# A change to a kernel

A Trainium2 kernel in Tile for eight cores. Each change is traced through the code before it is run; then its result is given, and at the end why.

## The inputs

From the reference program:

~~~python
D_MODEL = 1024
BATCH = 1
SEQ = 256
DEPTH = 2
MEM_LEN = 256
CONV_WIDTH = 256
CONV_K = 3
RET_HEADS = 4
RET_QK_DIM = 64
RET_V_DIM = 128
RET_CHUNK = 128
RET_QK = RET_HEADS * RET_QK_DIM
RET_V = RET_HEADS * RET_V_DIM
ROPE_BASE = 10000.0
SG_GROUPS = 4
SG_GROUP_DIM = 64
SG_WIDTH = SG_GROUPS * SG_GROUP_DIM
SG_CHUNK = 128
N_BRANCH = 3
XA_HEADS = 4
XA_HEAD_DIM = D_MODEL // XA_HEADS
D_FF = -(-8 * D_MODEL // (3 * 256)) * 256
EPS = 1e-6
IN_WIDTHS = (CONV_WIDTH, CONV_WIDTH, CONV_WIDTH,
             RET_QK, RET_QK, RET_V, RET_V,
             2 * SG_WIDTH,
             N_BRANCH * D_MODEL)
IN_COLS = int(sum(IN_WIDTHS))
IN_SPLITS = [int(s) for s in np.cumsum(IN_WIDTHS)[:-1]]
kernel_name = "hybrid_conv_retention_sgu_xattn_block"
_drawn_inputs = setup_float32
def setup_float32(seed: int = 0) -> dict:
    key = jax.random.key(0)
    ks = jax.random.split(key, 32)
    L = DEPTH
    f32 = jnp.float32
    def w(k, shape, fan_in):
        return jax.random.normal(k, shape, f32) * (fan_in ** -0.5)
    def gain(k, shape):
        return 1.0 + 0.02 * jax.random.normal(k, shape, f32)
    return {
        "x": jax.random.normal(ks[0], (BATCH, SEQ, D_MODEL), f32),
        "mem": jax.random.normal(ks[1], (BATCH, MEM_LEN, D_MODEL), f32),
        "norm_mix": gain(ks[2], (L, D_MODEL)),
        "w_in": w(ks[3], (L, D_MODEL, IN_COLS), D_MODEL),
        "conv_w": 0.5 * jax.random.normal(ks[4], (L, CONV_K, CONV_WIDTH), f32),
        "w_a_out": w(ks[5], (L, CONV_WIDTH, D_MODEL), CONV_WIDTH),
        "ret_gn": gain(ks[6], (L, RET_V)),
        "w_b_out": w(ks[7], (L, RET_V, D_MODEL), RET_V),
        "sg_ln": gain(ks[8], (L, SG_WIDTH)),
        "sg_w": w(ks[9], (L, SG_GROUPS, SG_CHUNK, SG_CHUNK), SG_CHUNK),
        "sg_b": 1.0 + 0.1 * jax.random.normal(ks[10], (L, SG_GROUPS, SG_CHUNK), f32),
        "w_c_out": w(ks[11], (L, SG_WIDTH, D_MODEL), SG_WIDTH),
        "w_o": w(ks[12], (L, D_MODEL, D_MODEL), D_MODEL),
        "norm_xa": gain(ks[13], (L, D_MODEL)),
        "norm_mem": gain(ks[14], (L, D_MODEL)),
        "xa_q": w(ks[15], (L, D_MODEL, D_MODEL), D_MODEL),
        "xa_k": w(ks[16], (L, D_MODEL, D_MODEL), D_MODEL),
        "xa_v": w(ks[17], (L, D_MODEL, D_MODEL), D_MODEL),
        "xa_o": w(ks[18], (L, D_MODEL, D_MODEL), D_MODEL),
        "norm_ffn": gain(ks[19], (L, D_MODEL)),
        "w1": w(ks[20], (L, D_MODEL, D_FF), D_MODEL),
        "w3": w(ks[21], (L, D_MODEL, D_FF), D_MODEL),
        "w2": w(ks[22], (L, D_FF, D_MODEL), D_FF),
        "final_norm": gain(ks[23], (D_MODEL,)),
    }
def setup_float32(seed=0):
    import zlib
    import numpy as np
    out = dict(_drawn_inputs(seed))
    spreads = {}
    factors = {'ret_gn': 6.311,
     'sg_ln': 8.0,
     'norm_xa': 8.0,
     'norm_mem': 8.0,
     'norm_ffn': 3.065,
     'final_norm': 2.906}
    for name, (base, spread) in spreads.items():
        noise = np.random.default_rng([zlib.crc32(name.encode()), seed]).standard_normal(out[name].shape)
        drawn = base * np.exp(spread * noise) if base else spread * noise
        out[name] = __import__('jax').numpy.asarray(drawn.astype(out[name].dtype))
    for name, factor in factors.items():
        out[name] = (out[name] * factor).astype(out[name].dtype)
    return out
def setup_inputs():
    return {k: jnp.asarray(v).astype(jnp.bfloat16) for k, v in setup_float32(0).items()}
~~~

## The kernel

This version passes the check below. Parts that the changes do not touch are left out, as marked.

~~~python
import numpy as np
import concourse.bass as bass
from concourse import mybir
F32 = mybir.dt.float32
BF = mybir.dt.bfloat16
FP = mybir.dt.float16
ACT = mybir.ActivationFunctionType
ALU = mybir.AluOpType
AX = mybir.AxisListType
ET = mybir.EngineType
EPS = 1e-6
ALL = ("core_a", "core_b", "hbm")
HEAD = ("core_a", "core_b")
def input_shard_spec():
    return {
        "conv_w": (None, None, ALL),
        "w_a_out": (None, None, ALL),
        "ret_gn": (None, HEAD),
        "w_b_out": (None, None, ALL),
        "sg_ln": (None, HEAD),
        "sg_w": (None, HEAD, None, None),
        "sg_b": (None, HEAD, None),
# ... lines 23 to 55 left out
def kernel(tc, ins, outs):
    nc = tc.nc
    V, S, G, PE, Q = nc.vector, nc.scalar, nc.gpsimd, nc.tensor, nc.sync
# ... lines 59 to 62 left out
    GROUPS = [list(range(8))]
    SYNC = mybir.DependencyInfo(mybir.DependencyClass.Sync, mybir.DependencyReason.DATA)
    from contextlib import ExitStack
    with ExitStack() as es:
# ... lines 67 to 70 left out
        def T(shape, dt, name, tag=None, bufs=1):
            return tp.tile(shape, dt, name=name, tag=tag or name, bufs=bufs)
        def W(shape, dt, name, tag=None):
            return wp.tile(shape, dt, name=name, tag=tag or name)
        cnt = [0]
        def BK(i, dt=F32):
            cnt[0] += 1
            return cp.tile([128, 512 if dt == F32 else 1024], dt, name=f"k{i}_{cnt[0]}", tag=f"b{i}")
# ... lines 79 to 84 left out
        cvr = xp.tile([128, 2, 256], FP, name="cvr")
        sgr = xp.tile([64, 8, 128], FP, name="sgr")
        rtr = xp.tile([128, 8, 2, 128], FP, name="rtr")
        mgr = xp.tile([128, 2, 8, 2, 128], FP, name="mgr")
        vtr = [xp.tile([128, 8, 256], FP, name=f"vtr{i}") for i in range(2)]
        ptr = xp.tile([128, 8, 2, 128], FP, name="ptr")
        X2, X3, X4, FFR = (xp.tile([128, 2, 8, 128], FP, name=nm) for nm in ("X2", "X3", "X4", "FFR"))
# ... lines 92 to 118 left out
        def D(out, in_, lim=True):
            i = Q.dma_start(out=out, in_=in_)
            if lim and len(dmas) >= depth[0]:
                tc.add_manual_dep(i.ins, dmas[-depth[0]].ins.name, SYNC, reason="bounded number of loads in flight")
# ... lines 123 to 138 left out
        wA, wZ, wC, wG = {}, {}, {}, {}
        wa, wb, wc, wo_, wk, wq, wv, xo, w1, w3, w2 = ({} for _ in range(11))
# ... lines 141 to 143 left out
        def load_A(l):
            w = w_in(l)
            A = wA[l] = W([128, 8, 256], BF, f"wA{l}", "wA")
            for a in range(2):
                ks = slice(a * 4, a * 4 + 4)
                D(A[:, ks, 0:64], w[:, ks, bass.ds(768 + h2 * 32, 64)], l)
                D(A[:, ks, 64:128], w[:, ks, bass.ds(1024 + h2 * 32, 64)], l)
                D(A[:, ks, 128:256], w[:, ks, bass.ds(1280 + h2 * 64, 128)], l)
        def load_Z(l):
            w = w_in(l)
            Z = wZ[l] = W([128, 8, 448], BF, f"wZ{l}", "wZ")
# ... lines 155 to 159 left out
        def load_C(l):
            w = w_in(l)
            C = wC[l] = W([128, 8, 96], BF, f"wC{l}", "wC")
            for i in range(3):
                D(C[:, :, i * 32:(i + 1) * 32], w[:, :, bass.ds(i * 256 + pid_s * 32, 32)])
        def load_gates(l):
            w = w_in(l)
            t = wG[l] = W([128, 8, 3, 128], BF, f"wG{l}", "wG")
            for i in range(3):
                for a in range(2):
                    ks = slice(a * 4, a * 4 + 4)
                    D(t[:, ks, i], w[:, ks, bass.ds(2816 + i * 1024 + pid_s * 128, 128)])
# ... lines 172 to 194 left out
        def load_wo(l):
            ld(wo_, l, "wo_", [128, 8, 128], ins["w_o"][l].rearrange("(k p) c -> p k c", p=128), 2)
        def load_wk(l):
            ld(wk, l, "wk", [128, 8, 256], ins["xa_k"][l].rearrange("(p k) c -> p k c", k=8), 2)
        def load_wq(l):
            ld(wq, l, "wq", [128, 8, 256], ins["xa_q"][l].rearrange("(k p) c -> p k c", p=128), 2)
        def load_wv(l):
            ld(wv, l, "wv", [128, 8, 128], ins["xa_v"][l].rearrange("(p k) c -> p k c", k=8))
# ... lines 203 to 256 left out
        fbank = [6]
        def FB(dt=F32):
            fbank[0] = 13 - fbank[0]
            return BK(fbank[0], dt)
        def warm(n, w=256):
            if n:
                ps = FB()
                for _ in range(n):
                    PE.matmul(ps[:, 0:w], wz[:, 0:128], wz[:, 0:w], start=True, stop=True)
# ... lines 266 to 268 left out
        gT = W([128, 56], F32, "gT")
# ... lines 270 to 272 left out
        def split_gain(dst, src):
            V.tensor_scalar(dst[:, 1], src, 2097153.0, None, ALU.mult)
            V.tensor_tensor(dst[:, 0], dst[:, 1], src, ALU.subtract)
            V.tensor_tensor(dst[:, 0], dst[:, 1], dst[:, 0], ALU.subtract)
            V.tensor_tensor(dst[:, 1], src, dst[:, 0], ALU.subtract)
        gxs = W([128, 2, 8], F32, "gxs")
        gms = W([128, 2, 8], F32, "gms")
        split_gain(gxs, gT[:, 0:8])
        gfd = W([128, 8, 128], FP, "gfd")
        def gmix(l, k): return gT[:, l * 8 + k:l * 8 + k + 1]
        def gxa(l, k): return gT[:, 16 + l * 8 + k:16 + l * 8 + k + 1]
        def gffn(l, k): return gT[:, 32 + l * 8 + k:32 + l * 8 + k + 1]
        def gfin(k): return gT[:, 48 + k:48 + k + 1]
        def small_prep(l):
            r = small_raw[l]
            f = W([32, 3], F32, f"cvf{l}")
            V.tensor_copy(f[:], r["cvw"][:])
            t = cvd[l] = W([32, 3, 32], FP, f"cvd{l}")
            for i in range(3):
                V.tensor_scalar(t[:, i], idf[0:32, 0:32], f[:, i:i + 1], None, ALU.mult)
            for dct, nm in ((gnt, "gn"), (sgb, "sgb")):
                dct[l] = W([128, 1], F32, f"{nm}f{l}")
                V.tensor_copy(dct[l][:], r[nm][:])
            ps = BK(7, BF)
            PE.transpose(ps[:, 0:128], r["sgw"][:], idb)
            t = sgw[l] = W([128, 128], F32, f"wsT{l}")
            V.tensor_tensor(t[:], ps[:, 0:128], trilT, ALU.mult)
# ... lines 300 to 303 left out
        with tc.collective(replica_groups=GROUPS, shared_outs=[t[:] for t in shared], sems=len(keys)) as cc:
            sem = {k: cc.sems[i] for i, k in enumerate(keys)}
            def exch(nm, l, src, pat, a2a=False, sizes=None):
                dst = ex[nm, l]
                kw = {"rearrange" if a2a else "repeat": pat, "sizes": sizes}
                inc = cc.remote_dma_broadcast_einops(dst, src, remote_sem=sem[nm, l], **kw)
                cc.wait_inc(sem[nm, l], inc, acquire=[dst])
            fill_q = []
            def fill(n=1):
                for _ in range(min(n, len(fill_q))):
                    fill_q.pop(0)()
            mmT = {}
            tabs = {}
            def mem_sq(c):
                if c == 0:
                    tabs["mss"] = T([128, 2], F32, "mss")
                    tabs["mr"] = T([128, 2], F32, "mr")
                junk = T([128, 1024], BF, f"junkm{c}", tag="junkt")
                S.activation(junk[:], memn[:, c], ACT.Square, accum_out=tabs["mss"][:, c:c + 1])
                if c == 1:
                    rstd_of(tabs["mr"], tabs["mss"][:], 2, 1.0 / 1024, EPS, 0)
            def mem_spread():
                dm = T([128, 2, 128], F32, "dm", tag="dg")
                ps = FB()
                for c in range(2):
                    V.tensor_scalar(dm[:, c], idf[:], tabs["mr"][:, c:c + 1], None, ALU.mult)
                    PE.matmul(ps[:, c * 128:(c + 1) * 128], onef[:], dm[:, c], start=True, stop=True)
                Rm = tabs["Rm"] = W([128, 256], F32, "Rm")
                S.activation(Rm[:], ps[:, 0:256], ACT.Copy)
            def mm_gains():
                V.tensor_copy(gmT[:], gmr[:])
                split_gain(gms, gmT[:, 0])
            def mm_half(l, j):
                if j == 0:
                    mmT[l] = W([128, 2 - l, 8, 256], FP, f"mm{l}")
                ps = FB(BF)
                pv = ps[:].rearrange("p (k r) -> p k r", k=4)
                for k4 in range(4):
                    k = 4 * j + k4
                    for c in range(2):
                        PE.transpose(pv[:, k4, c * 128:(c + 1) * 128], memn[:, c].rearrange("p (d k) -> p k d", k=8)[:, k], idb)
                tabs["mm", j] = pv
            def mm_evac(l, j):
                pv = tabs["mm", j]
                for k4 in range(4):
                    k = 4 * j + k4
                    for t in range(2 - l):
                        g = gmT[:, 1, k:k + 1] if l else gms[:, t, k:k + 1]
                        if j == 1:
                            S.activation(mmT[l][:, t, k], pv[:, k4], ACT.Copy, scale=g)
                        else:
                            V.tensor_scalar(mmT[l][:, t, k], pv[:, k4], g, None, ALU.mult)
            def t_K(l, db, half):
                n = 2 - l
                if db == 0 and half == 0:
                    tabs["kt", l] = T([128, 2, n, 256], FP, f"kt{l}", tag="kt")
                if half == 0:
                    tabs["kps"] = FB()
                ps = tabs["kps"]
                kt = tabs["kt", l]
                for k in range(half * 4, half * 4 + 4):
                    for t in range(n):
                        PE.matmul(ps[:, 0:256], wk[l][:, k, db * 128:(db + 1) * 128], mmT[l][:, t, k],
                                  start=(k == 0 and t == 0), stop=(k == 7 and t == n - 1))
                if half == 1:
                    if n == 2:
                        kf = T([128, 256], F32, f"kf{l}{db}", tag="kf")
                        V.tensor_tensor(kf[:], ps[:, 0:256], tabs["Rm"][:], ALU.mult)
                        S.activation(kt[:, db, 0], kf[:], ACT.Copy)
                        V.tensor_tensor(kt[:, db, 1], kf[:], kt[:, db, 0], ALU.subtract)
                    else:
                        V.tensor_tensor(kt[:, db, 0], ps[:, 0:256], tabs["Rm"][:], ALU.mult)
            def t_wqT(l, db):
                if db == 0:
                    tabs["wqT", l] = T([128, 2, 8, 128], BF, f"wqT{l}", tag="wqT")
                ps = FB(BF)
                for k in range(8):
                    PE.transpose(ps[:, k * 128:(k + 1) * 128], wq[l][:, k, db * 128:(db + 1) * 128], idb)
                o = tabs["wqT", l][:, db]
                if db == 0:
                    S.activation(o, ps[:].rearrange("p (k d) -> p k d", k=8), ACT.Copy)
                else:
                    V.tensor_copy(o, ps[:].rearrange("p (k d) -> p k d", k=8))
            def t_A(l, j):
                n = 2 - l
                if j == 0:
                    tabs["A", l] = W([128, n, 8, 256], FP, f"At{l}", "At")
                At, kt, wqT = tabs["A", l], tabs["kt", l], tabs["wqT", l]
                ps = FB()
                for kk in range(2):
                    k = 2 * j + kk
                    i = 0
                    for db in range(2):
                        for t in range(n):
                            PE.matmul(ps[:, kk * 256:kk * 256 + 256], wqT[:, db, k], kt[:, db, t], start=(i == 0), stop=(i == 2 * n - 1))
                            i += 1
                po = ps[:].rearrange("p (k m) -> p k m", k=2)
                for kk in range(2):
                    S.activation(At[:, 0, 2 * j + kk], po[:, kk], ACT.Copy, scale=gxa(l, 2 * j + kk))
                if n == 2:
                    for kk in range(2):
                        k = 2 * j + kk
                        V.scalar_tensor_tensor(At[:, 1, k], po[:, kk], gxa(l, k), At[:, 0, k], ALU.mult, ALU.subtract)
            def t_V(l):
                ps = FB()
                for k in range(8):
                    PE.matmul(ps[:, 0:256], wv[l][:, k], mmT[l][:, 0, k], start=(k == 0), stop=(k == 7))
                vt = T([128, 256], FP, f"vt{l}", tag="vt")
                V.tensor_tensor(vt[:], ps[:, 0:256], tabs["Rm"][:], ALU.mult)
                exch("vt", l, vt[:], "R p f -> S p R f")
            def t_B(l, hh):
# ... lines 415 to 417 left out
                for q in range(4):
                    h, mt = hh * 2 + q // 2, q % 2
                    for dh in range(2):
                        PE.matmul(ps[:, q * 128:(q + 1) * 128], vtr[l][:, 2 * h + dh, mt * 128:(mt + 1) * 128], xo[l][:, 2 * h + dh],
                                  start=(dh == 0), stop=(dh == 1))
                V.tensor_copy(tabs["B", l][:, 2 * hh:2 * hh + 2], ps[:].rearrange("p (a b c) -> p a b c", a=2, b=2))
            def queue_tabs(l):
                L = []
                for db in range(2):
                    L.append(lambda db=db: t_wqT(l, db))
                if l:
                    for j in range(2):
                        L.append(lambda j=j: (mm_half(1, j), mm_evac(1, j)))
                    L.append(lambda: t_V(l))
                    for db in range(2):
                        for half in range(2):
                            L.append(lambda db=db, half=half: t_K(l, db, half))
                for j in range(4):
                    L.append(lambda j=j: t_A(l, j))
                if not l:
                    L.append(lambda: t_V(l))
                for hh in range(2):
                    L.append(lambda hh=hh: t_B(l, hh))
                fill_q.extend(L)
            def prescale(w, l, k, eng):
                eng.tensor_scalar(w.bitcast(FP), w, gmix(l, k), None, ALU.mult)
            def sq_stat(sq, c, ps, col):
                for k in range(8):
                    PE.matmul(ps[:, col:col + 1], sq[:, c, k], oneb[:], start=(k == 0), stop=(k == 7))
            xres = None
            for l in range(2):
                n = 2 - l
                DT = F32 if l == 0 else FP
                ident = idf if l == 0 else idh
                if l == 0:
# ... lines 453 to 459 left out
                    H = [h[:].rearrange("p k c r -> p c k r") for h in Ht]
                    for bank, ks in ((3, (0, 1, 2)), (4, (3, 4, 5)), (5, (6, 7))):
# ... lines 462 to 466 left out
                        for i, k in enumerate(ks):
                            for t in range(2):
                                if bank == 3:
                                    S.activation(Ht[t][:, k], pv[:, i], ACT.Copy, scale=gxs[:, t, k:k + 1])
                                else:
                                    V.tensor_scalar(Ht[t][:, k], pv[:, i], gxs[:, t, k:k + 1], None, ALU.mult)
                    wAl, wZl, wCl, wGl = (w[0][:] for w in (wA, wZ, wC, wG))
                else:
                    H = [X4]
                    sq = T([128, 2, 8, 128], BF, "sqm", tag="sq")
                    for c in range(2):
                        S.activation(sq[:, c, 0:4], X4[:, c, 0:4], ACT.Square)
                        V.tensor_tensor(sq[:, c, 4:8], X4[:, c, 4:8], X4[:, c, 4:8], ALU.mult)
                    wAl, wZl, wCl, wGl = (w[1][:].bitcast(FP) for w in (wA, wZ, wC, wG))
                def own(t, k):
                    return H[t][:, bass.ds(np_, 1), k].rearrange("p o f -> p (o f)")
                psA = BK(0)
# ... lines 484 to 500 left out
                def f_ro():
                    V.tensor_scalar(roh[:], ro[:], 0.5, None, ALU.mult)
                    V.tensor_tensor(ro2[:, 0:1], ro[:], ro[:], ALU.mult)
                    V.tensor_tensor(ro2[:, 1:2], ro[:], roh[:], ALU.mult)
                    V.tensor_tensor(rk2[:, 0:1], rst[:, 0:1], rst[:, 0:1], ALU.mult)
                    V.tensor_scalar(dec2[:, 0], dec[:, 0], ro2[:, 0:1], None, ALU.mult)
                    V.tensor_scalar(dec2[:, 1], dec[:, 1], rk2[:, 0:1], None, ALU.mult)
                def bank_z():
                    for k in range(8):
                        for t in range(n):
                            st, sp = (k == 0 and t == 0), (k == 7 and t == n - 1)
                            PE.matmul(psZ[:, 0:448], own(t, k), wZl[:, k], start=st, stop=sp)
                def f_stat():
                    if l == 1:
                        sq_stat(sq, 0, pst, 0)
                        sq_stat(sq, 1, pst, 1)
                        rstd_of(rst, pst[:, 0:2], 2, 1.0 / 1024, EPS, l)
                    V.tensor_tensor(d[:], rst[:, 1:2], rst[:, 0:1], ALU.subtract)
                    V.scalar_tensor_tensor(ro[:], d[:], flag, rst[:, 0:1], ALU.mult, ALU.add)
                R_ = {}
                def rt(nm, shape, dt):
                    R_[nm] = T(shape, dt, f"{nm}{l}", tag=nm)
                    return R_[nm]
                def f_v():
                    S.activation(rt("vO", [128, 128], DT)[:], psA[:, 384:512], ACT.Copy)
                    S.activation(rt("vP", [128, 128], DT)[:], psA[:, 192:320], ACT.Copy)
                def f_rope():
                    t1, t2 = rt("rp1", [128, 3, 64], F32), rt("rp2", [128, 3, 64], F32)
                    tr = rt("tr", [128, 3, 64], DT)
                    qk = psA[:, 0:192].rearrange("p (i f) -> p i f", i=3)
                    V.tensor_tensor(t1[:], qk, rope[:, 0], ALU.mult)
                    V.tensor_tensor(t2[:, :, 0:32], qk[:, :, 32:64], rope[:, 1, :, 0:32], ALU.mult)
                    V.tensor_tensor(t2[:, :, 32:64], qk[:, :, 0:32], rope[:, 1, :, 32:64], ALU.mult)
                    V.tensor_tensor(tr[:], t1[:], t2[:], ALU.add)
                def f_pqt():
                    pqt = R_["pqt"] = BK(3, DT)
                    for i in range(3):
                        PE.transpose(pqt[0:64, i * 128:(i + 1) * 128], R_["tr"][:, i], ident[:])
                def f_qT():
                    S.activation(rt("qT", [64, 3, 128], DT)[:], R_["pqt"][0:64, 0:384].rearrange("p (i c) -> p i c", i=3), ACT.Copy)
                def f_dg():
                    dg = rt("dg", [128, 2, 128], F32)
                    for c in range(2):
                        V.tensor_scalar(dg[:, c], idf[:], rst[:, c:c + 1], None, ALU.mult)
                def f_psR():
                    ps = R_["psR"] = BK(4)
                    for c in range(2):
                        PE.matmul(ps[:, c * 128:(c + 1) * 128], onef[:], R_["dg"][:, c], start=True, stop=True)
                def f_Rb():
                    Rb = rt("Rb", [128, 256], F32)
                    S.activation(Rb[:], R_["psR"][:, 0:256], ACT.Copy)
                    R2 = rt("R2", [32, 256], F32)
                    G.tensor_tensor(R2[:], Rb[0:32], Rb[0:32], ALU.mult)
                def f_S():
                    ps = R_["psS"] = BK(4)
                    qT = R_["qT"]
                    for i in range(2):
                        PE.matmul(ps[:, i * 128:(i + 1) * 128], qT[:, 1 + i], qT[:, 0], start=True, stop=True)
                def f_Sm():
                    V.tensor_tensor(rt("Sm", [128, 2, 128], DT)[:], R_["psS"][:, 0:256].rearrange("p (a c) -> p a c", a=2), dec2[:], ALU.mult)
                def f_O():
                    ps = R_["psO"] = BK(0)
                    PE.matmul(ps[:, 0:128], R_["Sm"][:, 0], R_["vO"][:], start=True, stop=False)
                    PE.matmul(ps[:, 0:128], R_["Sm"][:, 1], R_["vP"][:], start=False, stop=True)
                def f_ostat():
                    st6, mv, rg = rt("st6", [128, 6], F32), rt("mv", [128, 2], F32), rt("rg", [128, 2], F32)
                    V.bn_stats(st6[:], R_["psO"][:, 0:128])
                    V.bn_aggr(mv[:], st6[:])
                    rstd_of(rg, mv[:, 1:2], 1, ro2[:, 0:1], EPS, l)
                def f_c1():
                    c1 = rt("c1", [128, 1], F32)
                    V.tensor_tensor(c1[:], R_["rg"][:, 0:1], ro2[:, 1:2], ALU.mult)
                    V.tensor_scalar(rt("dgc", [128, 128], DT)[:], ident[:], c1[:], None, ALU.mult)
                def f_thg():
                    S.activation(rt("thg", [128, 128], F32)[:], psZ[:, 320:448], ACT.Tanh, scale=roh[:])
                def f_sgt():
                    V.scalar_tensor_tensor(rt("sgt", [128, 128], F32)[:], R_["thg"][:], 1.0, psZ[:, 320:448], ALU.add, ALU.mult)
                def f_r1():
                    V.scalar_tensor_tensor(rt("r1", [128, 128], DT)[:], R_["psO"][:, 0:128], R_["mv"][:, 0:1], R_["sgt"][:], ALU.subtract, ALU.mult)
                def f_prt():
                    ps = R_["prt"] = BK(3)
                    PE.matmul(ps[:, 0:128], R_["r1"][:], R_["dgc"][:], start=True, stop=True)
                def f_rtp():
                    rtp = rt("rtp", [128, n, 128], FP)
                    S.activation(rtp[:, 0], R_["prt"][:, 0:128], ACT.Copy, scale=gnt[l][:])
                    if n == 2:
                        V.scalar_tensor_tensor(rtp[:, 1], R_["prt"][:, 0:128], gnt[l][:], rtp[:, 0], ALU.mult, ALU.subtract)
                    exch("rt", l, rtp[:], "R p t f -> S p R t f")
                def f_z1():
                    zx, zs = (rt(nm, [128, 320], F32) for nm in ("zx", "zs"))
                    S.activation(zx[:], psZ[:, 0:320], ACT.Copy, scale=ro[:])
                    S.activation(zs[:], psZ[:, 0:320], ACT.Square, scale=ro[:])
                    V.scalar_tensor_tensor(zs[:], zs[:], 1.0 / 0.044715, zx[:], ALU.add, ALU.mult)
                def f_z2():
                    S.activation(R_["zs"][:], R_["zs"][:], ACT.Tanh, scale=0.7978845608028654 * 0.044715)
                def f_z3():
                    zx = R_["zx"]
                    V.scalar_tensor_tensor(zx[:], R_["zs"][:], 1.0, zx[:], ALU.add, ALU.mult)
                    z6, zmv, zr = rt("z6", [128, 6], F32), rt("zmv", [128, 2], F32), rt("zr", [128, 2], F32)
                    V.bn_stats(z6[:], zx[:, 64:320])
                    V.bn_aggr(zmv[:], z6[:])
                    rstd_of(zr, zmv[:, 1:2], 1, 1.0, 4 * EPS, l)
                def f_vh():
                    V.scalar_tensor_tensor(rt("vh", [128, 64], DT)[:], R_["zx"][:, bass.ds(64 + jv * 32, 64)], R_["zmv"][:, 0:1], lnt[l][:], ALU.subtract, ALU.mult)
                def f_wsr():
                    V.tensor_scalar(rt("wsr", [128, 128], DT)[:], sgw[l][:], R_["zr"][:, 0:1], None, ALU.mult)
                def f_psV():
                    ps = R_["psV"] = BK(4)
                    PE.matmul(ps[:, 0:64], R_["wsr"][:], R_["vh"][:], start=True, stop=True)
                def f_yc():
                    V.scalar_tensor_tensor(rt("yc", [128, 64], DT)[:], R_["psV"][:, 0:64], sgb[l][:], R_["zx"][:, 0:64], ALU.add, ALU.mult)
                def f_pyt():
                    ps = R_["pyt"] = BK(0, DT)
                    PE.transpose(ps[0:64, 0:128], R_["yc"][:], ident[:])
                def f_sgp():
                    sgp = rt("sgp", [64, 128], FP)
                    S.activation(sgp[:], R_["pyt"][0:64, 0:128], ACT.Copy, scale=0.5)
                    exch("sg", l, sgp[:], "R p f -> S p R f")
                def f_conv():
                    psC = R_["psC"] = BK(2)
                    pc = psC[0:96, 0:256].rearrange("p (c r) -> p c r", c=2)
                    for k in range(8):
                        PE.matmul(pc, wCl[:, k], H[0][:, :, k], start=(k == 0), stop=(k == 7))
                def f_cev():
                    psC = R_["psC"]
                    ac, ab = rt("ac", [32, 256], F32), rt("ab", [32, 256], F32)
                    S.activation(ac[:], psC[32:64, 0:256], ACT.Copy)
                    S.activation(ab[:], psC[64:96, 0:256], ACT.Copy)
                    G.tensor_tensor(ac[:], ac[:], R_["R2"][:], ALU.mult)
                def f_ab():
                    ab = R_["ab"]
                    G.tensor_tensor(ab[:], ab[:], R_["Rb"][0:32], ALU.mult)
                def f_zp():
                    V.tensor_tensor(zp[:, 2:258], R_["psC"][0:32, 0:256], R_["ac"][:], ALU.mult)
                def f_tap():
                    for i in range(3):
                        PE.matmul(R_["psC"][0:32, 256:512], cvd[l][:, i], zp[:, i:i + 256], start=(i == 0), stop=(i == 2))
                def f_cvp():
                    cvp = rt("cvp", [32, 256], FP)
                    V.tensor_tensor(cvp[:], R_["psC"][0:32, 256:512], R_["ab"][:], ALU.mult)
                    exch("cv", l, cvp[:], "R (t p) f -> S (R p) t f", sizes={"t": 2, "p": 16})
                gth = T([128, 3, 2, 128], F32, f"gth{l}", tag="gth")
                gb = {}
                def gate(i, hf):
                    if hf == 0:
                        gb[i] = (BK(5) if i == 0 else FB(), 0)
                    b, o = gb[i]
                    ps = b[:, o:o + 256].rearrange("p (c r) -> p c r", c=2)
                    for k in range(hf * 4, hf * 4 + 4):
                        PE.matmul(ps, wGl[:, k, i], H[0][:, :, k], start=(k == 0), stop=(k == 7))
                def gpost(i):
                    b, o = gb[i]
                    ps = b[:, o:o + 256].rearrange("p (c r) -> p c r", c=2)
                    V.tensor_tensor(gth[:, i], ps, R_["Rb"][:].rearrange("p (c r) -> p c r", c=2), ALU.mult)
                    S.activation(gth[:, i], gth[:, i], ACT.Tanh, scale=0.5)
                if l == 0:
# ... lines 657 to 659 left out
                    mm_gains()
                    f_stat(), f_ro()
                    f_psR()
                    f_rope(), f_v(), f_Rb()
                    mem_sq(1)
                    mm_half(0, 0)
                    mm_half(0, 1)
                    f_pqt(), f_qT()
                    mm_evac(0, 0)
                    mm_evac(0, 1)
                    f_S(), f_Sm()
                    t_K(0, 0, 0)
                    f_O(), f_ostat()
                    bank_z()
                    small_prep(0)
                    mem_spread()
                    for k in range(8):
                        eng = V if k % 8 > 2 else G
                        eng.tensor_tensor(Ht[0][:, k], Ht[0][:, k], Ht[1][:, k], ALU.add)
                    f_thg(), f_z1(), f_sgt()
                    f_r1(), f_c1(), f_z2()
                    t_K(0, 0, 1)
                    f_prt(), f_rtp()
                    f_conv()
                    f_z3()
                    t_K(0, 1, 0)
                    f_cev()
                    f_zp(), f_vh(), f_ab()
                    t_K(0, 1, 1)
                    f_wsr()
                    f_psV(), f_yc()
                    gate(0, 0)
                    f_tap(), f_cvp()
                    f_pyt(), f_sgp()
                    gate(0, 1)
                    gpost(0)
                    for j in range(2):
                        G.tensor_tensor(mmT[0][:, 0, 4 * j:4 * j + 4], mmT[0][:, 0, 4 * j:4 * j + 4], mmT[0][:, 1, 4 * j:4 * j + 4], ALU.add)
                    for i in range(1, 3):
                        gate(i, 0), gate(i, 1), gpost(i)
                    queue_tabs(0)
                    fill(1)
                else:
                    bank_a()
                    f_stat()
                    bank_z()
                    f_rope(), f_v()
                    f_ro()
                    f_pqt(), f_qT()
                    f_dg()
                    f_S(), f_Sm()
                    f_psR()
                    f_z1(), f_thg()
                    f_conv()
                    f_z2(), f_sgt(), f_Rb()
                    f_O(), f_ostat(), f_r1()
                    f_z3(), f_cev()
                    gate(0, 0)
                    f_c1()
                    f_prt(), f_rtp()
                    f_vh(), f_wsr(), f_zp()
                    f_psV(), f_yc()
                    f_ab()
                    gate(0, 1)
                    f_tap()
                    f_pyt(), f_sgp(), f_cvp()
                    gpost(0)
                    for i in (1, 2):
                        gate(i, 0), gate(i, 1), gpost(i)
                mgp = T([128, 2, n, 128], FP, f"mgp{l}", tag="mgp")
                m1 = T([128, 2, 128], F32, f"m1{l}", tag="m1")
                m2 = T([128, 2, 128], F32, f"m2{l}", tag="m2")
# ... lines 732 to 756 left out
                if l == 0:
                    psx = FB(BF)
                    for c in range(2):
                        PE.transpose(psx[:, c * 128:(c + 1) * 128], xs[:, c], idb)
                    xres = T([128, 256], F32, "xres0", tag="xres", bufs=2)
                    V.tensor_copy(xres[:], psx[:, 0:256])
                    fill(3)
                    depth[0] = 4
                    load_A(1)
                    load_Z(1)
                    load_C(1)
                else:
                    fill(6)
                p2 = [BK(5), BK(0)]
                x2h = T([128, 2, 128], FP, f"x2h{l}", tag="x2h")
# ... lines 772 to 779 left out
                for c in range(2):
                    cs = slice(c * 128, c * 128 + 128)
                    V.scalar_tensor_tensor(x2[:, cs], p2[c][:, 0:128], 0.5, xres[:, cs], ALU.mult, ALU.add)
                if l == 0:
                    fill(3)
                    load_gates(1)
                    load_wk(1)
                    load_wv(1)
                    load_wq(1)
                else:
                    fill(20)
                At = tabs["A", l]
# ... lines 792 to 845 left out
                for c in range(2):
                    cs = slice(c * 128, c * 128 + 128)
                    V.tensor_tensor(x3[:, cs], p3[c][:, 0:128], x2[:, cs], ALU.add)
                warm(10)
                hf = T([128, 2, 8, 128], FP, f"hf{l}", tag="hf")
                sq = T([128, 2, 8, 128], BF, f"sqf{l}", tag="sq")
                psf = [BK(4), BK(5)]
                pu = [[BK(0), BK(1)], [BK(2), BK(3)]]
                hT = T([128, 2, 3, 128], FP, f"hT{l}", tag="hT")
                ffp = T([128, 2, 8, 128], FP, f"ffp{l}", tag="ffp")
                def ffn_mid(c):
                    th = T([128, 352], F32, f"th{l}{c}", tag="th", bufs=2)
                    S.activation(th[:], pu[c][0][:, 0:352], ACT.Tanh, scale=rfh[c][:])
                    V.scalar_tensor_tensor(th[:], th[:], 1.0, pu[c][0][:, 0:352], ALU.add, ALU.mult)
                    V.scalar_tensor_tensor(hdp[c][:, 0:352], th[:], rf2[c][:], pu[c][1][:, 0:352], ALU.mult, ALU.mult)
                def ffn_T(c):
                    pt = BK(4 + c, FP)
                    for i in range(3):
                        PE.transpose(pt[:, i * 128:(i + 1) * 128], hdp[c][:, i * 128:(i + 1) * 128], idh[:])
                    S.activation(hT[:, c], pt[:, 0:384].rearrange("p (i r) -> p i r", i=3), ACT.Copy)
                rfh, rf2 = {}, {}
                for c in range(2):
                    S.activation(sq[:, c], X3[:, c], ACT.Square)
                    for k in range(8):
                        V.tensor_scalar(hf[:, c, k], X3[:, c, k], gffn(l, k), None, ALU.mult)
                for c in range(2):
                    for k in range(8):
                        PE.matmul(pu[c][0][:, 0:352], hf[:, c, k], w1[l][:, k], start=(k == 0), stop=(k == 7))
                        PE.matmul(pu[c][1][:, 0:352], hf[:, c, k], w3[l][:, k], start=(k == 0), stop=(k == 7))
                        if k == 3:
                            sq_stat(sq, c, psf[c], 0)
# ... lines 877 to 879 left out
                            V.tensor_scalar(rfh[c][:], rf[:], 0.5, None, ALU.mult)
                            rf2[c] = T([128, 1], F32, f"rf2{l}{c}", tag="rf2", bufs=2)
                            V.tensor_tensor(rf2[c][:], rf[:], rfh[c][:], ALU.mult)
                    if l == 0 and c == 0:
                        for k in range(8):
                            prescale(wA[1][:, k], 1, k, V)
                    ffn_mid(c)
                    if l == 0 and c == 0:
                        small_prep(1)
                        for k in range(4):
                            prescale(wZ[1][:, k], 1, k, V)
                ffn_T(0)
                for c in range(2):
                    if c == 1:
# ... lines 894 to 907 left out
                if l == 0:
                    load_wo(1)
                    load_ffn(1)
                    for k in range(4, 8):
                        prescale(wZ[1][:, k], 1, k, V)
                    for k in range(8):
                        prescale(wC[1][:, k], 1, k, V)
                    warm(4)
                else:
                    warm(4)
                x4h = T([128, 2, 128], FP, f"x4h{l}", tag="x4h")
                for c in range(2):
# ... lines 920 to 924 left out
                if l == 0:
                    xres = T([128, 256], F32, "x4f", tag="xres", bufs=2)
                    for c in range(2):
                        cs = slice(c * 128, c * 128 + 128)
                        V.tensor_tensor(xres[:, cs], p4[c][:, 0:128], x3[:, cs], ALU.add)
                    for k in range(8):
                        prescale(wG[1][:, k].rearrange("p a b -> p (a b)"), 1, k, V)
                    fill(3)
            sq = T([128, 2, 8, 128], BF, "sqe", tag="sq")
            ott = T([128, 2, 1024], BF, "ott", tag="H0")
            for c in range(2):
# ... lines 936 to 954 left out
~~~

## The check

Each version is built for the chip and then run in the instruction-level simulator with its race detector on. The run must end, and the outputs must be finite and agree with the reference within bounds. A version can fail by a data race, a semaphore race, a deadlock, NaN or inf, wrong values, a read of memory that it has not written, or a refusal by the build. The simulator fills memory that was never written with NaN and refuses most reads of bytes that still belong to an earlier tile. Tile gives a tile its slot at its first write; tiles of one tag take their slots in the order in which the code first writes them, while other ready work may be reordered; a deadlock over slots is found when the kernel is built.

## Change 1, to the kernel above

~~~diff
--- before.py
+++ after.py
@@ -279,6 +279,12 @@
         gms = W([128, 2, 8], F32, "gms")
         split_gain(gxs, gT[:, 0:8])
         gfd = W([128, 8, 128], FP, "gfd")
+        gb16 = W([128, 2, 2, 8], BF, "gb16")
+        for i, o in ((0, 0), (1, 32)):
+            V.tensor_copy(gb16[:, i], gT[:, o:o + 16].rearrange("p (l k) -> p l k", l=2))
+        def gain_mul(out, in_, i, l, ks):
+            n = ks.stop - ks.start
+            V.tensor_tensor(out[:, ks], in_[:, ks], gb16[:, i, l, ks].unsqueeze(2).to_broadcast([128, n, 128]), ALU.mult)
         def gmix(l, k): return gT[:, l * 8 + k:l * 8 + k + 1]
         def gxa(l, k): return gT[:, 16 + l * 8 + k:16 + l * 8 + k + 1]
         def gffn(l, k): return gT[:, 32 + l * 8 + k:32 + l * 8 + k + 1]
@@ -293,7 +299,7 @@
             for dct, nm in ((gnt, "gn"), (sgb, "sgb")):
                 dct[l] = W([128, 1], F32, f"{nm}f{l}")
                 V.tensor_copy(dct[l][:], r[nm][:])
-            ps = BK(7, BF)
+            ps = FB(BF)
             PE.transpose(ps[:, 0:128], r["sgw"][:], idb)
             t = sgw[l] = W([128, 128], F32, f"wsT{l}")
             V.tensor_tensor(t[:], ps[:, 0:128], trilT, ALU.mult)
@@ -357,22 +363,28 @@
                 n = 2 - l
                 if db == 0 and half == 0:
                     tabs["kt", l] = T([128, 2, n, 256], FP, f"kt{l}", tag="kt")
-                if half == 0:
-                    tabs["kps"] = FB()
-                ps = tabs["kps"]
+                if half == 0 and (l or not db):
+                    tabs["kps"] = FB() if l else BK(5)
+                o = 0 if l else 256 * db
+                ps = tabs["kps"][:, o:o + 256]
                 kt = tabs["kt", l]
                 for k in range(half * 4, half * 4 + 4):
                     for t in range(n):
-                        PE.matmul(ps[:, 0:256], wk[l][:, k, db * 128:(db + 1) * 128], mmT[l][:, t, k],
+                        PE.matmul(ps, wk[l][:, k, db * 128:(db + 1) * 128], mmT[l][:, t, k],
                                   start=(k == 0 and t == 0), stop=(k == 7 and t == n - 1))
                 if half == 1:
-                    if n == 2:
-                        kf = T([128, 256], F32, f"kf{l}{db}", tag="kf")
-                        V.tensor_tensor(kf[:], ps[:, 0:256], tabs["Rm"][:], ALU.mult)
-                        S.activation(kt[:, db, 0], kf[:], ACT.Copy)
-                        V.tensor_tensor(kt[:, db, 1], kf[:], kt[:, db, 0], ALU.subtract)
-                    else:
-                        V.tensor_tensor(kt[:, db, 0], ps[:, 0:256], tabs["Rm"][:], ALU.mult)
+                    tabs["kp", l, db] = ps
+                    if l:
+                        kt_evac(l, db)
+            def kt_evac(l, db):
+                kt, ps = tabs["kt", l], tabs["kp", l, db]
+                if l == 0:
+                    kf = T([128, 256], F32, f"kf{l}{db}", tag="kf")
+                    V.tensor_tensor(kf[:], ps, tabs["Rm"][:], ALU.mult)
+                    S.activation(kt[:, db, 0], kf[:], ACT.Copy)
+                    V.tensor_tensor(kt[:, db, 1], kf[:], kt[:, db, 0], ALU.subtract)
+                else:
+                    V.tensor_tensor(kt[:, db, 0], ps, tabs["Rm"][:], ALU.mult)
             def t_wqT(l, db):
                 if db == 0:
                     tabs["wqT", l] = T([128, 2, 8, 128], BF, f"wqT{l}", tag="wqT")
@@ -407,7 +419,8 @@
             def t_V(l):
                 ps = FB()
                 for k in range(8):
-                    PE.matmul(ps[:, 0:256], wv[l][:, k], mmT[l][:, 0, k], start=(k == 0), stop=(k == 7))
+                    for t in range(2 - l):
+                        PE.matmul(ps[:, 0:256], wv[l][:, k], mmT[l][:, t, k], start=(k == 0 and t == 0), stop=(k == 7 and t == 1 - l))
                 vt = T([128, 256], FP, f"vt{l}", tag="vt")
                 V.tensor_tensor(vt[:], ps[:, 0:256], tabs["Rm"][:], ALU.mult)
                 exch("vt", l, vt[:], "R p f -> S p R f")
@@ -423,24 +436,25 @@
                 V.tensor_copy(tabs["B", l][:, 2 * hh:2 * hh + 2], ps[:].rearrange("p (a b c) -> p a b c", a=2, b=2))
             def queue_tabs(l):
                 L = []
-                for db in range(2):
-                    L.append(lambda db=db: t_wqT(l, db))
                 if l:
                     for j in range(2):
                         L.append(lambda j=j: (mm_half(1, j), mm_evac(1, j)))
                     L.append(lambda: t_V(l))
                     for db in range(2):
-                        for half in range(2):
-                            L.append(lambda db=db, half=half: t_K(l, db, half))
-                for j in range(4):
-                    L.append(lambda j=j: t_A(l, j))
-                if not l:
+                        L.append(lambda db=db: (t_K(l, db, 0), t_K(l, db, 1)))
+                    for db in range(2):
+                        L.append(lambda db=db: t_wqT(l, db))
+                    for j in range(4):
+                        L.append(lambda j=j: t_A(l, j))
+                else:
+                    for db in range(2):
+                        L.append(lambda db=db: t_wqT(l, db))
                     L.append(lambda: t_V(l))
+                    for j in range(4):
+                        L.append(lambda j=j: t_A(l, j))
                 for hh in range(2):
                     L.append(lambda hh=hh: t_B(l, hh))
                 fill_q.extend(L)
-            def prescale(w, l, k, eng):
-                eng.tensor_scalar(w.bitcast(FP), w, gmix(l, k), None, ALU.mult)
             def sq_stat(sq, c, ps, col):
                 for k in range(8):
                     PE.matmul(ps[:, col:col + 1], sq[:, c, k], oneb[:], start=(k == 0), stop=(k == 7))
@@ -472,12 +486,16 @@
                                     V.tensor_scalar(Ht[t][:, k], pv[:, i], gxs[:, t, k:k + 1], None, ALU.mult)
                     wAl, wZl, wCl, wGl = (w[0][:] for w in (wA, wZ, wC, wG))
                 else:
-                    H = [X4]
+                    Hg = T([128, 2, 8, 128], FP, "Hg", tag="H0")
+                    H = [Hg]
                     sq = T([128, 2, 8, 128], BF, "sqm", tag="sq")
                     for c in range(2):
-                        S.activation(sq[:, c, 0:4], X4[:, c, 0:4], ACT.Square)
-                        V.tensor_tensor(sq[:, c, 4:8], X4[:, c, 4:8], X4[:, c, 4:8], ALU.mult)
-                    wAl, wZl, wCl, wGl = (w[1][:].bitcast(FP) for w in (wA, wZ, wC, wG))
+                        for a in range(2):
+                            gain_mul(Hg[:, c], X4[:, c], 0, 1, slice(4 * a, 4 * a + 4))
+                    S.activation(sq[:, 0], X4[:, 0], ACT.Square)
+                    S.activation(sq[:, 1, 0:4], X4[:, 1, 0:4], ACT.Square)
+                    V.tensor_tensor(sq[:, 1, 4:8], X4[:, 1, 4:8], X4[:, 1, 4:8], ALU.mult)
+                    wAl, wZl, wCl, wGl = (w[1][:] for w in (wA, wZ, wC, wG))
                 def own(t, k):
                     return H[t][:, bass.ds(np_, 1), k].rearrange("p o f -> p (o f)")
                 psA = BK(0)
@@ -505,8 +523,8 @@
                     V.tensor_tensor(rk2[:, 0:1], rst[:, 0:1], rst[:, 0:1], ALU.mult)
                     V.tensor_scalar(dec2[:, 0], dec[:, 0], ro2[:, 0:1], None, ALU.mult)
                     V.tensor_scalar(dec2[:, 1], dec[:, 1], rk2[:, 0:1], None, ALU.mult)
-                def bank_z():
-                    for k in range(8):
+                def bank_z(ks=range(8)):
+                    for k in ks:
                         for t in range(n):
                             st, sp = (k == 0 and t == 0), (k == 7 and t == n - 1)
                             PE.matmul(psZ[:, 0:448], own(t, k), wZl[:, k], start=st, stop=sp)
@@ -643,7 +661,7 @@
                 gb = {}
                 def gate(i, hf):
                     if hf == 0:
-                        gb[i] = (BK(5) if i == 0 else FB(), 0)
+                        gb[i] = (BK(5) if i == 2 else FB(), 0)
                     b, o = gb[i]
                     ps = b[:, o:o + 256].rearrange("p (c r) -> p c r", c=2)
                     for k in range(hf * 4, hf * 4 + 4):
@@ -660,72 +678,76 @@
                     mm_gains()
                     f_stat(), f_ro()
                     f_psR()
-                    f_rope(), f_v(), f_Rb()
-                    mem_sq(1)
+                    f_rope(), f_v()
                     mm_half(0, 0)
                     mm_half(0, 1)
+                    warm(4)
                     f_pqt(), f_qT()
                     mm_evac(0, 0)
                     mm_evac(0, 1)
+                    warm(4)
                     f_S(), f_Sm()
                     t_K(0, 0, 0)
+                    f_Rb()
+                    mem_sq(1)
                     f_O(), f_ostat()
+                    small_prep(0)
                     bank_z()
-                    small_prep(0)
-                    mem_spread()
                     for k in range(8):
                         eng = V if k % 8 > 2 else G
                         eng.tensor_tensor(Ht[0][:, k], Ht[0][:, k], Ht[1][:, k], ALU.add)
                     f_thg(), f_z1(), f_sgt()
                     f_r1(), f_c1(), f_z2()
                     t_K(0, 0, 1)
+                    mem_spread()
                     f_prt(), f_rtp()
                     f_conv()
-                    f_z3()
+                    f_z3(), f_vh()
                     t_K(0, 1, 0)
                     f_cev()
-                    f_zp(), f_vh(), f_ab()
-                    t_K(0, 1, 1)
+                    f_zp(), f_ab()
+                    gate(0, 0)
                     f_wsr()
                     f_psV(), f_yc()
-                    gate(0, 0)
                     f_tap(), f_cvp()
                     f_pyt(), f_sgp()
                     gate(0, 1)
+                    t_K(0, 1, 1)
                     gpost(0)
-                    for j in range(2):
-                        G.tensor_tensor(mmT[0][:, 0, 4 * j:4 * j + 4], mmT[0][:, 0, 4 * j:4 * j + 4], mmT[0][:, 1, 4 * j:4 * j + 4], ALU.add)
-                    for i in range(1, 3):
-                        gate(i, 0), gate(i, 1), gpost(i)
+                    gate(1, 0), gate(1, 1)
+                    kt_evac(0, 0), kt_evac(0, 1)
+                    gpost(1)
+                    gate(2, 0), gate(2, 1), gpost(2)
                     queue_tabs(0)
-                    fill(1)
                 else:
                     bank_a()
+                    f_rope(), f_v()
                     f_stat()
-                    bank_z()
-                    f_rope(), f_v()
+                    bank_z(range(4))
+                    f_pqt(), f_qT()
+                    bank_z(range(4, 8))
                     f_ro()
-                    f_pqt(), f_qT()
+                    f_z1(), f_thg()
+                    f_S(), f_Sm()
+                    gate(0, 0)
                     f_dg()
-                    f_S(), f_Sm()
-                    f_psR()
-                    f_z1(), f_thg()
+                    f_O(), f_ostat()
                     f_conv()
-                    f_z2(), f_sgt(), f_Rb()
-                    f_O(), f_ostat(), f_r1()
-                    f_z3(), f_cev()
-                    gate(0, 0)
-                    f_c1()
+                    f_z2(), f_sgt(), f_r1()
+                    f_psR(), f_Rb()
+                    gate(0, 1)
+                    f_c1(), f_z3()
                     f_prt(), f_rtp()
-                    f_vh(), f_wsr(), f_zp()
+                    f_cev()
+                    f_vh(), f_zp(), f_ab()
+                    gate(1, 0)
+                    f_wsr()
                     f_psV(), f_yc()
-                    f_ab()
-                    gate(0, 1)
-                    f_tap()
-                    f_pyt(), f_sgp(), f_cvp()
-                    gpost(0)
-                    for i in (1, 2):
-                        gate(i, 0), gate(i, 1), gpost(i)
+                    f_tap(), f_cvp()
+                    f_pyt(), f_sgp()
+                    gate(1, 1)
+                    gpost(0), gpost(1)
+                    gate(2, 0), gate(2, 1), gpost(2)
                 mgp = T([128, 2, n, 128], FP, f"mgp{l}", tag="mgp")
                 m1 = T([128, 2, 128], F32, f"m1{l}", tag="m1")
                 m2 = T([128, 2, 128], F32, f"m2{l}", tag="m2")
@@ -765,6 +787,7 @@
                     load_A(1)
                     load_Z(1)
                     load_C(1)
+                    load_gates(1)
                 else:
                     fill(6)
                 p2 = [BK(5), BK(0)]
@@ -782,7 +805,6 @@
                     V.scalar_tensor_tensor(x2[:, cs], p2[c][:, 0:128], 0.5, xres[:, cs], ALU.mult, ALU.add)
                 if l == 0:
                     fill(3)
-                    load_gates(1)
                     load_wk(1)
                     load_wv(1)
                     load_wq(1)
@@ -846,7 +868,10 @@
                 for c in range(2):
                     cs = slice(c * 128, c * 128 + 128)
                     V.tensor_tensor(x3[:, cs], p3[c][:, 0:128], x2[:, cs], ALU.add)
-                warm(10)
+                if l == 0:
+                    fill(3)
+                else:
+                    warm(6)
                 hf = T([128, 2, 8, 128], FP, f"hf{l}", tag="hf")
                 sq = T([128, 2, 8, 128], BF, f"sqf{l}", tag="sq")
                 psf = [BK(4), BK(5)]
@@ -866,8 +891,8 @@
                 rfh, rf2 = {}, {}
                 for c in range(2):
                     S.activation(sq[:, c], X3[:, c], ACT.Square)
-                    for k in range(8):
-                        V.tensor_scalar(hf[:, c, k], X3[:, c, k], gffn(l, k), None, ALU.mult)
+                    for a in range(4):
+                        gain_mul(hf[:, c], X3[:, c], 1, l, slice(2 * a, 2 * a + 2))
                 for c in range(2):
                     for k in range(8):
                         PE.matmul(pu[c][0][:, 0:352], hf[:, c, k], w1[l][:, k], start=(k == 0), stop=(k == 7))
@@ -880,14 +905,7 @@
                             V.tensor_scalar(rfh[c][:], rf[:], 0.5, None, ALU.mult)
                             rf2[c] = T([128, 1], F32, f"rf2{l}{c}", tag="rf2", bufs=2)
                             V.tensor_tensor(rf2[c][:], rf[:], rfh[c][:], ALU.mult)
-                    if l == 0 and c == 0:
-                        for k in range(8):
-                            prescale(wA[1][:, k], 1, k, V)
                     ffn_mid(c)
-                    if l == 0 and c == 0:
-                        small_prep(1)
-                        for k in range(4):
-                            prescale(wZ[1][:, k], 1, k, V)
                 ffn_T(0)
                 for c in range(2):
                     if c == 1:
@@ -908,11 +926,7 @@
                 if l == 0:
                     load_wo(1)
                     load_ffn(1)
-                    for k in range(4, 8):
-                        prescale(wZ[1][:, k], 1, k, V)
-                    for k in range(8):
-                        prescale(wC[1][:, k], 1, k, V)
-                    warm(4)
+                    fill(1)
                 else:
                     warm(4)
                 x4h = T([128, 2, 128], FP, f"x4h{l}", tag="x4h")
@@ -927,8 +941,7 @@
                     for c in range(2):
                         cs = slice(c * 128, c * 128 + 128)
                         V.tensor_tensor(xres[:, cs], p4[c][:, 0:128], x3[:, cs], ALU.add)
-                    for k in range(8):
-                        prescale(wG[1][:, k].rearrange("p a b -> p (a b)"), 1, k, V)
+                    small_prep(1)
                     fill(3)
             sq = T([128, 2, 8, 128], BF, "sqe", tag="sq")
             ott = T([128, 2, 1024], BF, "ott", tag="H0")
~~~

### Trace

1. Hunks in order.
 - Gains: new `gb16` (SBUF, BF, [128,2,2,8]) and `gain_mul`.
 - `small_prep`: `BK(7, BF)` becomes `FB(BF)`.
 - `t_K`: layer 0 uses one `BK(5)` tile, columns 0:256 and 256:512; evacuation moves to `kt_evac`.
 - `t_V`: sums over `t` in PSUM.
 - `queue_tabs`: new order; layer 1 has 13 items instead of 15; `prescale` goes.
 - Layer 1 mix: `Hg` (tag `H0`), `H = [Hg]`, weights without bitcast.
 - `bank_z(ks)` can be split; gate 2 instead of gate 0 takes bank 5.
 - Both layers' stage order changes; the `mmT` fold and `fill(1)` go; two `warm(4)` are added.
 - `load_gates(1)` is earlier.
 - After x3: `fill(3)` or `warm(6)`.
 - `hf` through `gain_mul`; `prescale` calls removed; `fill(1)` replaces `warm(4)`; `small_prep(1)` moves to the end of layer 0.

2. `gb16`: i=0 copies `gT` columns 0:16 (`gmix`), i=1 copies 32:48 (`gffn`); index `[i, l, k]` matches `l * 8 + k`. `gT` is read by `split_gain` just before, so it is written. Does BF rounding lose gain bits? `setup_inputs` casts every input to bfloat16, so an unscaled gain survives exactly; the lines filling `gT` are not printed. `gain_mul` is one VectorE `tensor_tensor` on SBUF with a step-0 last dim: out [128,n,128], in [128,n,128], gain broadcast to the same. Slices for `hf` are 0:2, 2:4, 4:6, 6:8, for `Hg` 0:4 and 4:8, all eight k covered.

3. Is the layer 1 gain applied once everywhere? `prescale` multiplied `wA`, `wZ`, `wC`, `wG` by `gmix(1,k)` and stored FP bits, read through `bitcast(FP)`. Now neither happens, and `Hg = X4 * gmix` feeds all four through `own`, `f_conv` and `gate`. The loads write BF and `w[1][:]` reads BF. `sq` still squares `X4`, covering c=0 all k, c=1 0:4 and 4:8. The algebra is preserved. BF weights against FP activations already occur in `w1[l][:, k]` with `hf`, where `ld` makes the weights, and in layer 0's `wAl`.

4. `Hg` slot: [128,2,8,128] FP is 4096 bytes; `ott` in the same tag is 2*1024*2 = 4096. Layer 0's `Ht` is last read by its gate 2; `Hg` is last read by layer 1's gate 2; `ott` comes after the loop. The lifetimes are sequential.

5. `t_K` layer 0 flags. `t_K(0,0,0)`: k=0..3, t=0,1 into 0:256, start at (0,0). `t_K(0,0,1)`: k=4..7, stop at (7,1). Then `t_K(0,1,0)` starts in 256:512. The Trainium skill's PSUM page says a starting matmul clears the written-bits of the whole bank over its quadrants, not the data. Group 0 is complete by then and gets no further matmul, so its sum stays; group 1 continues in `t_K(0,1,1)` with no other start in that tile between. Does another bank 5 tile intervene? `gate(0)` and `gate(1)` use FB; `gate(2,0)` calls `BK(5)` after both `kt_evac`. No printed line intervenes.

6. `kt_evac` reads `tabs["kp", 0, db]`, set at half 1 for each db, and `tabs["Rm"]`, written by `mem_spread`, now after `t_K(0,0,1)` and before either evac. `mem_sq(1)` precedes `mem_spread`. `dm` shares tag `dg` with `f_dg`'s tile, whose reader `f_psR` is earlier. `t_A` sees both `kt` halves because `queue_tabs(0)` follows.

7. The first `warm(4)`. `mm_half(0,0)` takes FB bank X, `mm_half(0,1)` takes Y, then warm asks for X while `mm_evac(0,0)`, the reader of X, is written later. Can this cycle? The warm matmul waits for the release of X, hence for V's `mm_evac(0,0)`, which needs only `gms`, `pv` and a fresh `mmT`. On V it stands behind `f_rope`, which needs `psA` alone. No edge returns to warm. The second warm takes Y, after `mm_evac(0,1)` on S, which stands behind `f_qT`, which needs `f_pqt`, which may stand behind the first warm. The chain ends at V, so it is acyclic.

8. Bank 4 in layer 0: `f_psR` writes psR, `f_S` allocates a second `BK(4)` tile, and `f_Rb`, which reads psR, is now written after `f_S`, `f_Sm` and `t_K(0,0,0)`. Is psR overwritten before it is read? A slot is released only when all accessors of the tile are done, so `f_S`'s first write waits for `f_Rb`'s activation. Does `f_Rb` wait on `f_S`? Its inputs are psR and a new `Rb`; S work written between `f_psR` and it is `f_v`, `f_qT` and the `mm_evac(0,1)` copies, all fed by PE work before `f_S`. `f_Sm` on V waits for `f_S`, but `f_Rb` needs nothing from V after `f_Sm`. This costs delay, with no cycle.

9. Layer 0, rest: FB goes X (`small_prep`), Y (`mem_spread`), X (gate 0), Y (gate 1). Gate 0 is read by `gpost(0)` and gate 1 by `gpost(1)`, with no FB request between either pair that would need the same bank. `Ht[0] += Ht[1]` stays after `bank_z` and before `f_conv` and the gates. `f_z3` precedes `f_vh`; `f_Rb` precedes `f_cev`, `f_ab`, `gpost`.

10. Layer 1 order: `bank_a`, `f_rope`, `f_v` read `psA` only. `f_stat` precedes `f_ro`, `f_dg`; `f_ro` precedes `f_z1`, `f_thg`, `f_Sm`, `f_ostat`. psS is read by `f_Sm` before `f_psR` takes bank 4, and `f_Rb` precedes `f_psV`. psO is read by `f_r1` before `f_pyt` takes bank 0. `bank_z(range(4))` starts at k=0, `range(4, 8)` stops at k=7; the transposes between go to bank 3. `f_zp` precedes `f_tap`, and `f_ab` precedes `f_cvp`. Gates 0 and 1 hold different FB banks until both gposts. Every producer stands first.

11. `t_V` layer 0: the fold into `mmT[:,0]` on G is gone; sixteen matmuls sum t=0 and t=1, start at (0,0), stop at (7,1). For l=1 the stop index is t==0. Same total, no missing term.

12. Fill counts. Layer 0 queue: wqT0, wqT1, V, A0..A3, B0, B1, nine. Printed fills before `At = tabs["A", l]` were 1+3+3 = 7 and are now 6, reaching A2. Does A3 come late? Even before, the two B items needed a fill that is not printed, and `queue_tabs(1)` is not printed either; lines 732–756, 772–779 and 792–845 are left out. The last trip therefore cannot be counted; this remains a risk, not a finding.

13. Layer 1 queue, if extended before the new `fill(3)` and popped by the printed fills alone: 3 runs mm0, mm1, V; `fill(1)` runs K0; `fill(3)` runs K1, wqT0, wqT1; `fill(6)` runs four A, two B. That is 13 exactly, which suits the new counts. `t_V(1)` reads `wv[1]`, `t_K(1)` `wk[1]`, both loaded after x2; `mmT[1]` is written first. The `kt` and `wqT` slots follow layer 0's last `t_A`, FIFO.

14. Loads: `load_gates(1)` reuses tag `wG` after layer 0's gate 2. `load_wv(1)` follows `t_V(0)`, third in the queue and reached by the first `fill(3)`. `small_prep(1)` sets `cvd`, `gnt`, `sgb`, `sgw` before layer 1 uses them; its FB tile is read at once. Exchanges use their own `sem[nm, l]` and only move.

15. Weighing: no certain fault was found. The riskiest new access is `f_Rb`'s read of psR after `f_S` is written, closed by the release rule over `BK(4)`. The open risk is A3 in layer 0 against unprinted fills. The forecast is a pass.

Verdict before the run: it passes the check (chance of passing: 75 in 100).

### Result

The version read memory that it had not written, or went out of bounds.

~~~text
concourse.bass_interp.WorkerFailure: Worker process crashed during simulation: 1 (exit code 1), 3 (exit code 1), 4 (exit code 1), 5 (exit code 1), 6 (exit code 1), 7 (exit code 1), 8 (exit code 1)
Worker 1 raised RuntimeError: Attempt to read data for sbuf tensor At0_828 (id: 135) accessed memory that's uninitialized
(The other workers' errors are in this exception's `raised`, and on stderr.)
~~~

## Trying a fix

Step 12 names the fault: `At0` of the message is the `At{l}` tile of layer 0, and six items stop at A2, so k 6 and 7 are unwritten. Removing `fill(1)` set it off. One more item must run; beside A0..A2, `fill(4)` keeps the new order.

~~~diff
--- before.py
+++ after.py
@@ -805,5 +805,5 @@
                     V.scalar_tensor_tensor(x2[:, cs], p2[c][:, 0:128], 0.5, xres[:, cs], ALU.mult, ALU.add)
                 if l == 0:
-                    fill(3)
+                    fill(4)
                     load_wk(1)
                     load_wv(1)
~~~

The two fills before `At = tabs["A", l]` now run 3 + 4 = 7 items: both `t_wqT`, `t_V` and all four `t_A`. Two `t_B` items remain, as before the change, so the left-out fills likely still suffice. Each added item takes one `FB` bank and reads it at once; no space is added. The main risk is a later fault in layer 1, which the crash may have hidden. Chance of passing: 85 in 100.

The patched version passed the check.

The run confirms that a seventh item before `At = tabs["A", l]` suffices; the patched version was not run on a chip. The patch cures the fault and keeps the new queue order, with one more item ahead of `load_wk(1)`. "Removing `fill(1)` set it off" is half the cause: in the old order six pops still reach A3, so the move of V counts too. By the same count the earlier `fill(3)` could take the extra item. That the left-out fills cover both `t_B` items was a guess.

## Why change 1 failed

`fill` runs builders from a first-in queue, so an item not yet popped has emitted no instruction. The rule comes from the code and the message: Tile orders conflicting accesses already written in program order, and cannot put a later-emitted write before an earlier read of the same bytes.

Two things protected these lines before the change. A3 stood sixth, ahead of V, and the printed fills popped seven. Either margin alone was enough: the old order with six pops ends at A3, and the new order with seven pops ends at A3. The change took both.

A chip would use whatever bytes lay in that quarter of `At`, so its attention scores would be wrong too.

The trace in hindsight. Step 12 held the fault and let it go. It counted six pops "reaching A2" and asked "Does A3 come late?", then answered with "Even before, the two B items needed a fill that is not printed". That concerns B0 and B1, not A3.

The step never set the old order beside the new one. Old: A3 sixth with seven pops. New: A3 seventh with six. Both orders stand in the `queue_tabs` hunk, and all three fills and the line `At = tabs["A", l]` are printed. An unseen fill before that line was held possible, though no printed line needed one. The lines that read `At` are left out; that no left-out fill ran A3 before them is shown by the message, and by the pass with one more item.

Step 13's total of thirteen is right, 3+1+3+6, but it starts from a queue without layer 0 items. Step 12 had just left A3, B0 and B1 unpopped at the `At` line, and the trace did not connect the two. Step 15 then reduced the missing item to an "open risk". The patched version passes with one more pop, so the count in step 12 was enough to decide the case.

To carry over. When a change reorders a queue of deferred builders or removes one of its `fill` calls, list the items popped before each consumer in the old and new versions and check that the last producer the consumer needs is among them.
